# A change to a kernel

A Trainium2 kernel in raw Bass. Each change is traced through the code before it is run; then its result is given, and at the end why.

## The inputs

From the reference program:

~~~python
D_MODEL = 1024
BATCH = 1
SEQ = 512
DEPTH = 1
GRID_W = 64
CTX_LEN = 256
D_MIX = D_MODEL
ML_HEADS = 4
ML_HEAD_DIM = 128
ML_WIDTH = ML_HEADS * ML_HEAD_DIM
HG_HEADS = 4
HG_HEAD_DIM = 128
HG_WIDTH = HG_HEADS * HG_HEAD_DIM
ML_COLS = 4 * ML_WIDTH + 4 * ML_HEADS
HG_COLS = 5 * HG_WIDTH
IN_COLS = ML_COLS + HG_COLS
CONV_W = 3
D_FF = 2816
ML_CHUNK = 64
HG_CHUNK = 32
N_MOD = 6
EPS = 1e-6
F32 = jnp.float32
DEPTH_2 = 2
SB_HEADS = 4
SB_HEAD_DIM = 64
Q_BLOCK = 128
RET_HEADS = 4
RET_QK_DIM = 64
RET_V_DIM = 128
RET_CHUNK = 128
ROPE_BASE = 10000.0
POOL_GROUPS = 4
POOL_GROUP_DIM = 64
POOL_WINDOWS = (2, 4, 8, 16)
N_BRANCHES = 3
SB_W = SB_HEADS * SB_HEAD_DIM
RET_QK_W = RET_HEADS * RET_QK_DIM
RET_V_W = RET_HEADS * RET_V_DIM
POOL_W = POOL_GROUPS * POOL_GROUP_DIM
SPLITS = (SB_W, SB_W, SB_W, RET_QK_W, RET_QK_W, RET_V_W, RET_V_W, POOL_W, N_BRANCHES * D_MODEL)
D_IN = SB_W * 3 + RET_QK_W * 2 + RET_V_W * 2 + POOL_W + N_BRANCHES * D_MODEL
def setup_inputs(seed=0):
    out = dict(first_inputs(seed))
    for name, value in second_inputs(seed + 1).items():
        if name != "x":
            out[name + "_2"] = value
    return out
def setup_inputs(seed=0):
    import zlib
    import numpy as np
    out = dict(_drawn_inputs(seed))
    spreads = {}
    factors = {'mlstm_norm_w': 3.033,
     'hgrn_lb_logits': 8.0,
     'g_ffn1_2': 4.332,
     'pool_scale_2': 23.045,
     'g_ffn2_2': 38.364,
     'g_final_2': 22.72,
     'g_mix_2': 4.499}
    for name, (base, spread) in spreads.items():
        noise = np.random.default_rng([zlib.crc32(name.encode()), seed]).standard_normal(out[name].shape)
        drawn = base * np.exp(spread * noise) if base else spread * noise
        out[name] = __import__('jax').numpy.asarray(drawn.astype(out[name].dtype))
    for name, factor in factors.items():
        out[name] = (out[name] * factor).astype(out[name].dtype)
    return out
~~~

## The kernel

This version passes the check below. Parts that the changes do not touch are left out, as marked.

~~~python
from contextlib import ExitStack
import concourse.bass as bass
import numpy as np
from concourse import mybir
F32 = mybir.dt.float32
F32R = mybir.dt.float32r
U8 = mybir.dt.uint8
ALU = mybir.AluOpType
ACT = mybir.ActivationFunctionType
P = 128
D = 1024
KD = D // P
T = 512
FF = 2816
KF = FF // P
EPS = 1e-6
LAYERS = 2
SLAB = 256
SB_HEADS, SB_DIM = 4, 64
RET_HEADS, RET_DIM = 4, 64
TT = T // P
UP_STEPS = FF // SLAB
# ... lines 23 to 25 left out
PAD = 16
# ... lines 27 to 31 left out
TA = T + CT
TAT = TA // P
GRID = (T // 64, 64)
ML_HEADS, HG_HEADS = 4, 4
# ... lines 36 to 49 left out
OUT1_SLABS = D // SLAB
# ... lines 51 to 56 left out
N_COL = n_col
# ... lines 58 to 75 left out
HG_USE = uses_[0]
OUT1_USE = HG_USE + HG_HEADS
UP1_USE = OUT1_USE + OUT1_SLABS // 2
DOWN1_USE = UP1_USE
BASE_USE = DOWN1_USE + KD // 2
OUT1_AT = 2 + IN1_SLABS
# ... lines 82 to 84 left out
NORMS1 = 4
# ... lines 86 to 91 left out
MIX_SLABS, MIX_USES = 30, 24
SB_USE, FILL_USE, RET_USE, BRANCH_USE = 2, 1, 6, (6, 10)
RET_ORDER = (0, 1, 3, 2)
def build(nc, io):
    with ExitStack() as ctx:
        base = [(nc.sbuf_base + 63) // 64 * 64]
        def place(name, shape, dt, at=None):
            size = int(np.prod(shape[1:])) * (1 if dt == U8 else 4)
            if at is None:
                at = base[0]
                base[0] = (at + size + 63) // 64 * 64
            return nc.alloc_sbuf_tensor_at(name, shape, dt, offset=at)
        def sem(name):
            return ctx.enter_context(nc.semaphore(name))
        x = place("x", [P, KD, T], F32)
        hh = place("hh", [P, KD, T], F32R)
        hl = place("hl", [P, KD, T], F32R)
        raw_at = base[0]
        raw = [place(f"raw{b}", [P, 8, SLAB], F32) for b in range(2)]
        whi = [place(f"whi{b}", [P, 8, SLAB], F32R) for b in range(2)]
        wlo = [place(f"wlo{b}", [P, 8, SLAB], F32R) for b in range(2)]
        modraw = raw + [place(f"modraw{b}", [P, 8, SLAB], F32, raw_at + 4 * 8 * SLAB * b) for b in range(2, 6)]
        arena = base[0]
        TILE = 4 * T
        uh = place("uh", [P, KF, T], F32R)
        ul = place("ul", [P, KF, T], F32R)
        scratch = base[0]
        sil = [place(f"sil{b}", [P, 2, T], F32) for b in range(2)]
        ut = place("ut", [P, 2, T], F32)
        sq = [place(f"sq{b}", [P, T], F32, scratch + b * TILE) for b in range(2)]
        std = place("std", [P, T], F32, scratch + 2 * TILE)
        rstd = place("rstd", [P, T], F32, scratch + 3 * TILE)
        hn = [place(f"hn{b}", [P, T], F32, scratch + (4 + b) * TILE) for b in range(2)]
        ident = place("ident", [P, P], F32)
        ones = place("ones", [P, P], F32)
        eps = place("eps", [P, 1], F32)
        col = place("col", [P, N_COL], F32)
        pad_at = (base[0] + 63) // 64 * 64
# ... lines 130 to 134 left out
        wsc = place("wsc", [P, 3, KD], F32)
# ... lines 136 to 141 left out
        VW = HEAD_DIM + 1
        nought = place("nought", [1, 2 * VW], mybir.dt.bfloat16)
        emt = place("emt", [P, 2, TT, ML_HEADS], F32)
        def tile_at(name, shape, n, dt=F32):
            return place(name, shape, dt, int(arena + n * TILE))
# ... lines 147 to 156 left out
        GI = [tile_at(f"gi{d}", [4, TA], 28.0625 + 1.5 * d) for d in range(2)]
        GF = [tile_at(f"gf{d}", [4, TA], 31.0625 + 1.5 * d) for d in range(2)]
# ... lines 159 to 174 left out
        ym_h = tile_at("ym_h", [P, 4, T], 36, F32R)
        ym_l = tile_at("ym_l", [P, 4, T], 40, F32R)
# ... lines 177 to 197 left out
        yh_h = place("yh_h", [P, HG_HEADS, TA], F32R, scratch)
        yh_l = tile_at("yh_l", [P, HG_HEADS, TA], 30, F32R)
# ... lines 200 to 206 left out
        mrstd = place("mrstd", [P, T], F32, pad_at)
# ... lines 208 to 222 left out
        sp_ = tile_at("sp", [P, LIVE_ALL], 27)
# ... lines 224 to 237 left out
        gates = tile_at("gates", [P, 3, 2, T], 24.5)
        mg = tile_at("mg", [P, 2, T], 8)
# ... lines 240 to 246 stand in the diff
        hi_done, split_done, slab_used = sem("hi_done"), sem("split_done"), sem("slab_used")
        tick, vtick, stick, atick = sem("pool_tick"), sem("dve_tick"), sem("sync_tick"), sem("act_tick")
        pm_free = [sem("pm_free0"), sem("pm_free1")]
        sq_done, sq_added, sq_summed, std_done, rstd_done = sem("sq_done"), sem("sq_added"), sem("sq_summed"), sem("std_done"), sem("rstd_done")
        hn_done, hh_done, hl_done = sem("hn_done"), sem("hh_done"), sem("hl_done")
        hidden_done = sem("hidden_done")
        const_loaded, const_made = sem("const_loaded"), sem("const_made")
        x_loaded, ctx_loaded = sem("x_loaded"), sem("ctx_loaded")
# ... lines 255 to 274 left out
        x_mixed, usilu_done, centred, up_product = sem("x_mixed"), sem("usilu_done"), sem("centred"), sem("up_product")
# ... lines 276 to 279 left out
        z_ready, abs_done, exp_done, ln_done = sem("z_ready"), sem("abs_done"), sem("exp_done"), sem("ln_done")
        sp_done, sp_masked, logw_ready, w_done, w_masked, sb_out = (
            sem("sp_done"), sem("sp_masked"), sem("logw_ready"), sem("w_done"), sem("w_masked"), sem("sb_out"))
        sb_hi = sem("sb_hi")
        win_done, pd_done, pool_out, pool_scaled, pool_hi, pool_done = (
            sem("win_done"), sem("pd_done"), sem("pool_out"), sem("pool_scaled"), sem("pool_hi"), sem("pool_done"))
        s_ready, a_done, ret_out, ret_sq, ret_ss, ret_log, ret_rstd, ret_y = (
            sem("s_ready"), sem("a_done"), sem("ret_out"), sem("ret_sq"), sem("ret_ss"), sem("ret_log"), sem("ret_rstd"),
# ... lines 288 to 294 stand in the diff
            return col[:, COL_AT[name] + at:COL_AT[name] + at + n]
        def mod_col(part, k, ctx_=0):
            return modc[:, KD * part + k, ctx_:ctx_ + 1]
        def live(d, j):
            return slice(P * j, T) if d == 0 else slice(0, P * j + P)
        def ffn_gain(l, f):
# ... lines 301 to 306 stand in the diff
            (r0, r1), (c0, c1) = (((max(0, e - 1), n + min(0, e - 1)) for e, n in zip((tap // 3, tap % 3), GRID)))
            dr, dc = tap // 3 - 1, tap % 3 - 1
            return ap[:, r0:r1, c0:c1], (slice(r0 - dr, r1 - dr), slice(c0 - dc, c1 - dc))
# ... lines 310 to 332 left out
        def ffn_slab(l, f):
            return BASE_SLAB + l * (2 * FFN_SLABS + MIX_SLABS) + f * (FFN_SLABS + MIX_SLABS)
        def ffn_use(l, f):
            return BASE_USE + l * (2 * FFN_USES + MIX_USES) + f * (FFN_USES + MIX_USES)
# ... lines 337 to 348 left out
        def _(sp):
# ... lines 350 to 368 left out
            for i, (name, c0) in enumerate(IN1):
# ... lines 370 to 373 left out
                if name == "gate":
                    src = io["w_in"][0].rearrange("(h k p) n -> h p k n", p=P, h=2)[i - 6][:, :, c0:c0 + P]
                    dst = raw[i % 2][:].rearrange("p k n -> p (k n)")[:, 0:KD // 2 * P].rearrange("p (k n) -> p k n", n=P)
# ... lines 377 to 404 left out
            def ffn(l, f):
# ... lines 406 to 412 left out
                s1 = s0 + 2 * UP_STEPS
                w2v = w2[l].rearrange("(h k p) n -> h p k n", p=P, h=2)
                down_loads(s1, w2v)
            def mix(l):
# ... lines 417 to 423 left out
                with sp.Fori(0, 4) as j:
# ... lines 425 to 430 left out
                    for k0, n, name in ((0, 2, "sb"), (2, 4, "ret"), (6, 2, "pool")):
                        sp.dma_start(raw[1][:, k0:k0 + n, :], slab_view(io[f"w_branch_{name}_2"], l, SLAB * j)).then_inc(raw_loaded[1], 16)
                with sp.Fori(0, 2) as j:
                    for b in range(2):
                        sp.wait_ge(split_done, s0 + 26 + b - 1 + 2 * j)
                        sp.sem_inc(stick, 1)
                        sp.dma_start(raw[b][:], slab_view(io["w_out_2"], l, SLAB * (2 * j + b))).then_inc(raw_loaded[b], 16)
            for l in range(LAYERS):
                ffn(l, 0)
# ... lines 440 to 447 stand in the diff
        def loads_before(l, stage, b):
            n = (BASE_SLAB - 2) // 2 + l * (2 * FFN_SLABS + MIX_SLABS) // 2 + (EXTRA * l if b == 1 else 0)
# ... lines 450 to 455 left out
        def _(pool):
# ... lines 457 to 554 left out
            def up_step(q, j):
                split(UP1_AT + 4 + 2 * j, 0, up_loads + 3 + j)
                hidden_product(q, j)
                split(UP1_AT + 5 + 2 * j, 1, up_loads + 3 + j)
                hidden_low(q, j)
# ... lines 560 to 569 left out
            with pool.Fori(2, KD) as n:
                for b in range(2):
                    split(DOWN1_AT + b + 2 * n, b, down_loads + 1 + n, DOWN_K * P)
            for l in range(LAYERS):
# ... lines 574 to 579 stand in the diff
                    act.wait_ge(sq_added, 8 * n + k - 1)
                nc.scalar.activation(sq[k % 2][:, 0:W], src[:, k, :], ACT.Square).then_inc(sq_done, 1)
        def act_high(k, gain):
            at = bass.ds(k, 1)
            nc.scalar.activation(hh[:, at, :], x[:, at, :], ACT.Copy, scale=col[:, bass.ds(gain + k, 1)]).then_inc(hh_done, 1)
        def act_squares_down(act, n, u1, high=None):
            with act.Fori(0, KD // 2) as j:
                for i in range(2):
                    act.wait_ge(pm_free[i], u1 + 1 + j)
                    if high is not None:
                        act.sem_inc(atick, 1)
                        act_high(2 * j + i, high)
                    act.wait_ge(sq_added, 8 * n + i - 1 + 2 * j)
                    act.sem_inc(atick, 1)
                    nc.scalar.activation(sq[i][:].rearrange("p (o t) -> p o t", o=1), x[:, bass.ds(2 * j + i, 1), :], ACT.Square).then_inc(sq_done, 1)
        def act_root(act, n, W=T, rstd=rstd):
            nc.scalar.preload_act_table_set("natural_log_exp_and_others")
            act.wait_ge(sq_summed, n + 1)
            nc.scalar.activation(rstd[:, 0:W], pa[0][:, 0:W], ACT.Ln, bias=eps[:], scale=1.0 / D).then_inc(std_done, 1)
            act.wait_ge(std_done, n + 1)
            nc.scalar.activation(rstd[:, 0:W], rstd[:, 0:W], ACT.Exp, scale=-0.5).then_inc(rstd_done, 1)
        @block.scalar
        def _(act):
# ... lines 603 to 607 left out
            def norm_h(n, nh, src=x, W=T, hi=hh, shift=None, squares=True):
                if n >= 2:
                    if squares:
                        act_squares(act, n, src, W)
                    act_root(act, n, W)
                for k in range(KD):
                    act.wait_ge(hn_done, 8 * n + k + 1)
                    if shift is None:
                        nc.scalar.activation(hi[:, k, :], hn[k % 2][:, 0:W], ACT.Copy).then_inc(hh_done, 1)
                    else:
                        nc.scalar.activation(hi[:, k, :], hn[k % 2][:, 0:W], ACT.Identity, bias=shift(k)).then_inc(hh_done, 1)
# ... lines 619 to 623 left out
            def first():
# ... lines 625 to 641 left out
                for i in range(4):
# ... lines 643 to 656 left out
                    for t in range(2):
                        act.wait_ge(conv_step, CONV_AT[2 * i + t + 1])
                        dst, w = (mq[:, 2 * i + t, :], T) if i < 2 else (mk[:, 2 * i + t - 4, :], TA)
# ... lines 660 to 678 left out
                for g in range(4):
                    d = g // 2
                    dst = (GI, GF)[g % 2][d]
# ... lines 682 to 767 left out
                for i in range(10, IN1_SLABS):
# ... lines 769 to 775 left out
                    elif name in ("hq", "hg"):
                        dst = hq if name == "hq" else hg
# ... lines 778 to 829 left out
                        head_root(h - 1, pm[0][:, 0, :])
                mod_rest(HG_N - 1)
# ... lines 832 to 841 stand in the diff
                        w = col[:, bass.ds(COL_AT["ffn_conv"] + 2 * KF * 4 + KF * b + i + 2 * j, 1)]
                        if i == 0:
                            act.wait_ge(hidden_done, 2 * j - 1) if not isinstance(j, int) or j > 1 else None
                        else:
                            act.sem_inc(atick, 1)
                        nc.scalar.activation(gated[q][b][:, i, :], up_bank(q, b, i), ACT.Copy, scale=w).then_inc(centred, 1)
# ... lines 848 to 851 left out
                def up_step(q, j):
                    take_centre(q, 0, j)
                    if not isinstance(j, int) or j:
                        hidden_high(1 - q, j - 1)
                    take_centre(q, 1, j)
                    act.wait_ge(conv_step, CONV1 + 16 + 32 * j)
                    nc.scalar.activation(gated[q][0][:], gated[q][0][:], ACT.Silu).then_inc(usilu_done, 1)
                for j in range(3):
                    up_step(j % 2, j)
                with act.Fori(0, (UP_STEPS - 3) // 2) as m:
                    for q in (1, 0):
                        up_step(q, 2 * m + 4 - q)
# ... lines 864 to 887 stand in the diff
                for p in range(2):
                    act.wait_ge(pm_free[p], u0)
                act_root(act, n, rstd=mrstd)
                act.wait_ge(rcol_ready, l + 1)
                nc.scalar.activation(mrcol[:], pa[1][:, 0:TT], ACT.Copy).then_inc(rcol_done, 1)
# ... lines 893 to 958 left out
                for m in range(KD // 2):
                    act.wait_ge(pm_free[m % 2], u0 + BRANCH_USE[m % 2] + 13 + m // 2)
                    for k in (2 * m, 2 * m + 1):
                        act_high(k, ffn_gain(l, 1))
                    for k in (2 * m, 2 * m + 1):
                        act.wait_ge(sq_added, 8 * (n + 1) + k - 1)
                        nc.scalar.activation(sq[k % 2][:], x[:, k, :], ACT.Square).then_inc(sq_done, 1)
            for l in range(LAYERS):
# ... lines 967 to 973 stand in the diff
            if start:
                nc.vector.tensor_copy(acc, sq[0][:, 0:W]).then_inc(sq_added, 1)
            else:
                v.wait_ge(sq_added, done - 1)
                nc.vector.tensor_tensor(acc, acc, sq[i][:, 0:W], ALU.add).then_inc(sq_added, 1)
        def dve_squares(v, n, W=T):
            for k in range(KD):
                dve_square(v, n, k % 2, 8 * n + k + 1, k == 0, W)
        def dve_low(v, n, k, gain):
            v.wait_ge(hh_done, 8 * (n - 1) + 1 + k)
            at = bass.ds(k, 1)
            nc.vector.scalar_tensor_tensor(hl[:, at, :], x[:, at, :], col[:, bass.ds(gain + k, 1)], hh[:, at, :].bitcast(F32),
                                           ALU.mult, ALU.subtract).then_inc(hl_done, 1)
        def dve_down(v, n, s1, add, low=None):
            def pair(j, first):
                for i in range(2):
                    v.wait_ge(slab_used, s1 + 3 + i + 4 * j)
                    add(i, 2 * j + i)
                    if not (first and i == 0):
                        if low is not None:
                            dve_low(v, n, 2 * j + i - 1, low)
                        dve_square(v, n, 1 - i, 8 * n + i + 2 * j, first)
            pair(0, True)
            with v.Fori(1, KD // 2) as j:
                pair(j, False)
            if low is not None:
                dve_low(v, n, KD - 1, low)
                v.sem_inc(hn_done, KD)
            dve_square(v, n, 1, 8 * n + KD)
        def dve_rstd(v, n):
            v.wait_ge(rstd_done, n + 1)
            if n >= 2:
                v.wait_ge(hn_done, 8 * n)
        def dve_norm(v, n, nh, gain, out=None, src=x, W=T, hi=hh, lo=hl, shift=None):
# ... lines 1008 to 1011 left out
            def scaled(k):
                dst = hn[k % 2][:, 0:W] if out is None else out[:, k, :]
# ... lines 1014 to 1031 left out
        def _(v):
# ... lines 1033 to 1280 left out
            def first():
# ... lines 1282 to 1294 left out
                for i, j in enumerate((1, 0)):
                    nc.vector.scalar_tensor_tensor(wsc[:, i, :], modc[:, KD:2 * KD, j], 1.0, cols("norm1", 0, KD), ALU.add, ALU.mult).then_inc(mod_done, 1)
                v.sem_inc(mod_done, 2)
                v.wait_ge(mod_done, 5)
                dve_norm(v, 0, 0, lambda k: wsc[:, 0, k:k + 1], None, cx, CT, ch, cl, lambda k: mod_col(0, k, 1))
                dve_norm(v, 1, 1, lambda k: wsc[:, 1, k:k + 1], shift=lambda k: mod_col(0, k))
                mlstm()
# ... lines 1302 to 1316 stand in the diff
                        for e, tap in enumerate(t_ for t_ in range(9) if t_ != 4):
                            for i in range(2):
                                src, at = tap_views(image(up_bank(q, b, i)), tap)
                                dst = image(gated[q][b][:, i, :])[:, at[0], at[1]]
# ... lines 1321 to 1324 left out
                                w = col[:, bass.ds(COL_AT["ffn_conv"] + 2 * KF * tap + KF * b + i + 2 * j, 1)]
                                nc.vector.scalar_tensor_tensor(dst, src, w, dst, ALU.mult, ALU.add).then_inc(conv_step, 1)
                up_conv(0, 0)
# ... lines 1328 to 1350 stand in the diff
                n = NORMS1 + 3 * l + 2 * f
                dve_rstd(v, n)
# ... lines 1353 to 1359 stand in the diff
                    v.wait_ge(slab_used, s0 + 2 + 2 * j)
                    nc.vector.tensor_tensor(ut[:], pm[1][:], root, ALU.mult).then_inc(pm_free[1], 1)
                    v.wait_ge(pm_free[1], u0 + 1 + j)
                    v.wait_ge(usilu_done, q + 1 + j)
                    nc.vector.tensor_tensor(ut[:], sil[0][:], ut[:], ALU.mult).then_inc(up_product, 1)
                    v.wait_ge(up_product, q + 1 + j)
                    v.sem_inc(vtick, 1)
# ... lines 1367 to 1377 stand in the diff
                    v.wait_ge(pm_free[p], u0)
                nc.vector.memset(wpool[:], 0.0).then_inc(mixc_made, 1)
# ... lines 1380 to 1395 left out
                def fill(i):
# ... lines 1397 to 1402 left out
                    dst = {3: rraw[0][:], 4: rraw[1][:], 7: u[:, :, PAD:], 8: sil[0][:], 9: sil[1][:], 10: gates[:, 0], 11: gates[:, 1], 12: gates[:, 2]}[i]
                    nc.vector.scalar_tensor_tensor(dst, pm[1][:], RET_DIM ** -0.5 if i == 4 else 1.0, root, ALU.mult, ALU.mult).then_inc(pm_free[1], 1)
                def rotate(i):
                    dst = (q_r, k_r)[i]
# ... lines 1407 to 1417 left out
                W = PAD + T
# ... lines 1419 to 1546 left out
                with v.Fori(1, 4) as j:
                    for g in range(3):
                        v.wait_ge(slab_used, s0 + 10 + g + 1 + 4 * j)
                        nc.vector.tensor_tensor(gates[:, g], pm[g % 2][:], root, ALU.mult).then_inc(pm_free[g % 2], 1)
                    merge(j)
                for m in range(KD // 2):
# ... lines 1553 to 1574 stand in the diff
            return nc.tensor.matmul(out, wl, ah, start=False, stop=stop)
        @block.tensor
        def _(pe):
            pe.wait_ge(const_loaded, 16 * 4)
            pe.wait_ge(const_made, 4)
            def norm(n, W=T):
                if n:
# ... lines 1582 to 1587 stand in the diff
                    for i in range(2):
                        c = slice(P * i, P * i + P)
                        last = mm3(pm[use][:, i, :], whi[b][:, k, c], wlo[b][:, k, c], hh[:, k, :], hl[:, k, :], k == 0, k == KD - 1)
                return last
            def slab_t(b, ah, al, use, n):
                for i in range(2):
                    c = slice(P * i, P * i + P)
                    for k in range(KD):
                        last = mm3(pm[use][:, i, :], whi[b][:, k, c], wlo[b][:, k, c], ah[:, k, :], al[:, k, :], k == 0, k == KD - 1)
                return last
            def slab_tok(b, use):
                for t in range(TT):
                    c = slice(P * t, P * t + P)
                    o = pm[use][:, t // 2, SLAB * (t % 2):SLAB * (t % 2) + SLAB]
                    for k in range(KD):
                        nc.tensor.matmul(o, hh[:, k, c], whi[b][:, k, :], start=k == 0, stop=False)
# ... lines 1604 to 1626 stand in the diff
                        pe.wait_ge(pm_free[b], u0 + j)
                        slab_t(b, hh, hl, b, KD).then_inc(slab_used, 1)
                s1, u1 = s0 + 2 * UP_STEPS, u0 + UP_STEPS
                def down(j, first):
                    for b in range(2):
                        for i in range(2):
                            pe.wait_ge(split_done, s1 + 2 * b + i + 1 + 4 * j)
                            if b == 0:
                                pe.wait_ge(pm_free[i], u1 + j)
                            h, o = (a[i][:].rearrange("p k n -> p (k n)") for a in (whi, wlo))
                            for k in range(DOWN_K):
                                if first and i == 0 and (k == 0 or b == 1 and k == DOWN_K - 2):
                                    pe.wait_ge(hidden_done, 1 + hidden - 2 * UP_STEPS + (DOWN_K + 1 if b == 0 else 2 * UP_STEPS - 2 * (k == 0)))
                                c = slice(P * k, P * k + P)
                                last = mm3(pm[i][:, 0, :], h[:, c], o[:, c], uh[:, DOWN_K * b + k, :], ul[:, DOWN_K * b + k, :],
# ... lines 1642 to 1654 stand in the diff
                    for k in range(KD):
                        last = mm3(pa[p][:, CT * i:CT * i + CT], whi[b][:, k, c], wlo[b][:, k, c], ch[:, k, :], cl[:, k, :], k == 0, k == KD - 1)
# ... lines 1657 to 1708 left out
            def mlstm():
# ... lines 1710 to 1752 left out
                def turned(h):
                    pe.wait_ge(ml_unit, h + 1)
                    pe.wait_ge(mb_copied, 2 * min(h + 2, ML_HEADS - 1) + 1)
                    if h:
                        pe.wait_ge(ml_h, h)
                    for t in range(TT):
                        last = nc.tensor.transpose(pa[2][:, P * t:P * t + P], ysum[:, t, :], ident[:])
                    last.then_inc(ml_turned, 1)
# ... lines 1761 to 1858 left out
            def first():
# ... lines 1860 to 1869 left out
                for i in range(11, IN1_SLABS):
                    in1(i)
# ... lines 1872 to 1893 stand in the diff
                    for k in range(KD):
                        if isinstance(j, int) and j == 0 and b == 0:
                            pe.wait_ge(hl_done, 8 * 2 + k + 1)
# ... lines 1897 to 1899 left out
                    last.then_inc(slab_used, 1)
# ... lines 1901 to 1930 left out
            def mix(l):
                s0, u0 = mix_slab(l), mix_use(l)
# ... lines 1933 to 2041 left out
                for m in range(KD // 2):
# ... lines 2043 to 2047 left out
                    else:
                        for k in range(KD):
                            pe.wait_ge(mg_done, 1 + 4 * l + k // 2 + 1)
                            for i in range(2):
                                c = slice(P * i, P * i + P)
                                last = mm3(pm[b][:, i, :], whi[b][:, k, c], wlo[b][:, k, c], mg_h[:, k, :], mg_l[:, k, :], k == 0, k == KD - 1)
                    last.then_inc(slab_used, 1)
            first()
            for l in range(LAYERS):
# ... lines 2057 to 2070 stand in the diff
    j, i = np.meshgrid(np.arange(P), np.arange(P), indexing="xy")
    c["c_trineg"] = -(i >= j).astype(np.float32)
    c["c_onesneg"] = -np.ones((P, P), np.float32)
# ... lines 2074 to 2122 left out
~~~

## The check

Each version is built for the chip and then run in the instruction-level simulator with its race detector on. The run must end, and the outputs must be finite and agree with the reference within bounds. A version can fail by a data race, a semaphore race, a deadlock, NaN or inf, wrong values, a read of memory that it has not written, or a refusal by the build. The simulator fills memory that was never written with NaN and refuses most reads of bytes that still belong to an earlier tile.

## Change 1, to the kernel above

~~~diff
--- before.py
+++ after.py
@@ -240,7 +240,13 @@
         mt = tile_at("mt", [P, 2, T], 10)
         mg_h = tile_at("mg_h", [P, KD, T], 0, F32R)
         mg_l = tile_at("mg_l", [P, KD, T], 36, F32R)
-        uh_f = tile_at("yfin", [P, KD, T], 0)
+        std2 = place("std2", [P, T], F32, scratch + 4 * TILE)
+        epsm = place("epsm", [P, P], F32, pad_at + 2 * TILE)
+        fwg = place("fwg", [P, KD], F32)
+        eps2 = place("eps2", [P, 1], F32)
+        diag = place("diag", [P, KD, P], F32, pad_at)
+        lastsq = [place(f"lastsq{i}", [P, T], F32, scratch + i * TILE) for i in range(2)]
+        ocol = place("ocol", [P, TT], F32)
         pm = [ctx.enter_context(nc.psum_tensor(f"pm{b}", [P, 2, T], F32)) for b in range(2)]
         pa = [ctx.enter_context(nc.psum_tensor(f"pa{b}", [P, T], F32)) for b in range(4)]
         raw_loaded = [sem("raw_loaded0"), sem("raw_loaded1")]
@@ -288,7 +294,10 @@
             sem("ret_y"))
         gr_silu, gr_prod, gr_hi, gr_done = sem("gr_silu"), sem("gr_prod"), sem("gr_hi"), sem("gr_done")
         branch_out, mix_sum, mg_hi, mg_done = sem("branch_out"), sem("mix_sum"), sem("mg_hi"), sem("mg_done")
-        out_tr, out_copied, out_stored = sem("out_tr"), sem("out_copied"), sem("out_stored")
+        out_tr, out_copied, out_stored = sem("out_tr"), [sem(f"out_copied{i}") for i in range(3)], sem("out_stored")
+        first_copied = sem("first_copied")
+        fin_set, fin_made, out_half, x_final = sem("fin_set"), sem("fin_made"), sem("out_half"), sem("x_final")
+        diag_made, tail_sums, tail_log, tail_col = sem("diag_made"), sem("tail_sums"), sem("tail_log"), sem("tail_col")
         GAINS = {"ffn1": COL_AT["g_ffn1"], "mix": COL_AT["g_mix"], "ffn2": COL_AT["g_ffn2"], "final": COL_AT["g_final"],
                  "pool": COL_AT["pool_scale"]}
         def cols(name, at, n=1):
@@ -301,6 +310,13 @@
             return GAINS[f"ffn{f + 1}"] + KD * l
         def next_gain(l, f):
             return GAINS["mix"] + KD * l if f == 0 else ffn_gain(l + 1, 0) if l + 1 < LAYERS else None
+        n_out = NORMS1 + 3 * LAYERS
+        out_bank = [pa[0][:], pa[1][:], pa[2][:], pa[3][:], pm[0][:, 1, :], pm[1][:, 1, :], pm[0][:, 0, :], pm[1][:, 0, :]]
+        OUT_DVE, OUT_ACT = (3, 4, 5, 6, 7), (1, 2)
+        def tokens_of(ap):
+            return ap.rearrange("p (t q) -> p t q", q=P)
+        def out_scale():
+            return ocol[:].rearrange("p (t o) -> p t o", o=1).to_broadcast([P, TT, P])
         def gains(at):
             return lambda k: col[:, at + k:at + k + 1]
         def tap_views(ap, tap):
@@ -440,8 +456,8 @@
                 mix(l)
                 ffn(l, 1)
             ov = io["out"].rearrange("b (t p) (k q) -> p (b t) k q", p=P, q=P)
-            for k in range(KD):
-                sp.wait_ge(out_copied, k + 1)
+            for k, e, n in ((3, 0, 1), (1, 1, 1), (4, 0, 2), (0, 2, 1), (5, 0, 3), (2, 1, 2), (6, 0, 4), (7, 0, 5)):
+                sp.wait_ge(out_copied[e], n)
                 sp.dma_start(ov[:, :, k, :], x[:, k, :].rearrange("p (t q) -> p t q", q=P)).then_inc(out_stored, 16)
             sp.wait_ge(out_stored, 16 * KD)
         EXTRA = 2 * 4
@@ -574,6 +590,9 @@
                 ffn(l, 0)
                 mix(l)
                 ffn(l, 1)
+            pool.wait_ge(tail_col, 1)
+            pool.wait_ge(first_copied, 1)
+            nc.gpsimd.tensor_tensor(tokens_of(x[:, 0, :]), tokens_of(x[:, 0, :]), out_scale(), ALU.mult).then_inc(out_copied[2], 1)
         def act_squares(act, n, src, W):
             for k in range(KD):
                 if 8 * n + k >= 2:
@@ -832,10 +851,22 @@
                 act.wait_ge(pm_free[0], OUT1_USE)
                 head_square(HG_HEADS - 1, hq)
                 head_root(HG_HEADS - 1, pm[0][:, 0, :])
-                act.wait_ge(x_mixed, OUT1_SLABS)
-                for p in range(2):
-                    act.wait_ge(pm_free[p], UP1_USE)
-                norm_h(2, 2, shift=lambda k: mod_col(3, k))
+                nc.scalar.preload_act_table_set("natural_log_exp_and_others")
+                for k in range(KD):
+                    if k % 2:
+                        act.wait_ge(pm_free[k // 2 % 2], OUT1_USE + k // 4 + 1)
+                    else:
+                        act.wait_ge(x_mixed, k // 2 + 1)
+                    act.wait_ge(sq_added, 8 * 2 + k - 1)
+                    nc.scalar.activation(sq[k % 2][:], x[:, k, :], ACT.Square).then_inc(sq_done, 1)
+                act.wait_ge(sq_summed, 3)
+                nc.scalar.activation(rstd[:], pa[0][:], ACT.Ln, bias=eps[:], scale=1.0 / D).then_inc(std_done, 1)
+                act.wait_ge(std_done, 3)
+                act.wait_ge(pm_free[0], UP1_USE)
+                nc.scalar.activation(pm[0][:, 0, :], rstd[:], ACT.Exp, scale=-0.5).then_inc(rstd_done, 1)
+                for k in range(KD):
+                    act.wait_ge(hn_done, 8 * 2 + k + 1)
+                    nc.scalar.activation(hh[:, k, :], pm[1][:, k % 2, :], ACT.Identity, bias=mod_col(3, k)).then_inc(hh_done, 1)
                 def take_centre(q, b, j):
                     act.wait_ge(slab_used, UP1_AT + 1 + b + 2 * j)
                     for i in range(2):
@@ -864,24 +895,51 @@
                 hidden_high((UP_STEPS - 1) % 2, UP_STEPS - 1)
                 for k in range(KD):
                     act.wait_ge(pm_free[k % 4 // 2], DOWN1_USE + 2 * (k // 4) + k % 2 + 1)
-                    act.wait_ge(sq_added, 8 * 3 + k - 1)
-                    nc.scalar.activation(sq[k % 2][:], x[:, k, :], ACT.Square).then_inc(sq_done, 1)
-                act_root(act, 3)
-                n = NORMS1
-                for k in range(KD):
-                    act.wait_ge(hn_done, 8 * (n - 1) + k + 1)
-                    act_high(k, ffn_gain(0, 0))
-                    act.wait_ge(sq_added, 8 * n + k - 1)
-                    nc.scalar.activation(sq[k % 2][:], x[:, k, :], ACT.Square).then_inc(sq_done, 1)
+                    if k == 0:
+                        act.wait_ge(fin_made, 1)
+                    nc.scalar.activation(hh[:, k, :], x[:, k, :], ACT.Copy, scale=fwg[:, k:k + 1]).then_inc(hh_done, 1)
+                    act.wait_ge(sq_added, 8 * 3 + 2 * k - 1)
+                    nc.scalar.activation(sq[0][:], x[:, k, :], ACT.Square).then_inc(sq_done, 1)
+                    act.wait_ge(sq_added, 8 * 3 + 2 * k)
+                    nc.scalar.activation(sq[1][:], x[:, k, :], ACT.Square, scale=cols("final_norm", k)).then_inc(sq_done, 1)
             first()
             def ffn(l, f):
                 s0, u0 = ffn_slab(l, f), ffn_use(l, f)
                 n = NORMS1 + 3 * l + 2 * f
-                act_root(act, n)
+                if l or f:
+                    act_root(act, n)
+                else:
+                    nc.scalar.preload_act_table_set("natural_log_exp_and_others")
+                    act.wait_ge(fin_set, 2)
+                    for i, (dst, bias) in enumerate(((rstd, eps2), (mrstd, eps))):
+                        act.wait_ge(sq_summed, n + i)
+                        nc.scalar.activation(dst[:], pa[1 - i][:], ACT.Ln, bias=bias[:], scale=1.0 / D).then_inc(std_done, 1)
+                        act.wait_ge(std_done, n + i)
+                        nc.scalar.activation(dst[:], dst[:], ACT.Exp, scale=-0.5).then_inc(rstd_done, 1)
                 with act.Fori(0, UP_STEPS) as j:
                     act.wait_ge(pm_free[0], u0 + 1 + j)
                     nc.scalar.activation(sil[0][:], sil[0][:], ACT.Silu).then_inc(usilu_done, 1)
-                act_squares_down(act, n + 1, u0 + UP_STEPS, next_gain(l, f))
+                if next_gain(l, f):
+                    act_squares_down(act, n + 1, u0 + UP_STEPS, next_gain(l, f))
+                    return
+                nc.scalar.preload_act_table_set("natural_log_exp_and_others")
+                for k in range(KD):
+                    act.wait_ge(pm_free[k % 2], u0 + UP_STEPS + 1 + k // 2)
+                    if k == 4:
+                        act.wait_ge(out_tr, 1)
+                        nc.scalar.activation(x[:, 0, :], out_bank[0], ACT.Copy).then_inc(first_copied, 1)
+                    act.wait_ge(sq_added, 8 * n_out + k - 1)
+                    nc.scalar.activation(sq[k % 2][:], x[:, k, :], ACT.Square).then_inc(sq_done, 1)
+                act.wait_ge(tail_sums, 1)
+                nc.scalar.activation(ocol[:], pa[0][:, 0:TT], ACT.Ln, bias=eps[:], scale=1.0 / D).then_inc(tail_log, 1)
+                act.wait_ge(tail_log, 1)
+                nc.scalar.activation(ocol[:], ocol[:], ACT.Exp, scale=-0.5).then_inc(tail_col, 1)
+                act.wait_ge(tail_col, 1)
+                act.wait_ge(out_tr, KD)
+                for k in OUT_ACT:
+                    for t in range(TT):
+                        last = nc.scalar.activation(x[:, k, P * t:P * t + P], out_bank[k][:, P * t:P * t + P], ACT.Copy, scale=ocol[:, t:t + 1])
+                    last.then_inc(out_copied[1], 1)
             def mix(l):
                 s0, u0 = mix_slab(l), mix_use(l)
                 n = NORMS1 + 3 * l + 1
@@ -967,7 +1025,6 @@
                 ffn(l, 0)
                 mix(l)
                 ffn(l, 1)
-            act_root(act, NORMS1 + 3 * LAYERS)
         def dve_square(v, n, i, done, start=False, W=T):
             acc = (std if n else cstd)[:, 0:W]
             v.wait_ge(sq_done, done)
@@ -1302,15 +1359,34 @@
                 hgrn()
                 for i in range(OUT1_SLABS):
                     p = i % 2
-                    v.wait_ge(slab_used, OUT1_AT + i + 1)
                     for t in range(2):
                         k = 2 * i + t
                         if t:
                             v.wait_ge(x_mixed, i + 1)
+                        if t or i < OUT1_SLABS - 1:
+                            v.wait_ge(slab_used, OUT1_AT + i + 1)
+                        else:
+                            v.wait_ge(out_half, 1)
                         nc.vector.scalar_tensor_tensor(x[:, k, :], pm[p][:, t, :], mod_col(2, k), x[:, k, :], ALU.mult, ALU.add).then_inc(
                             pm_free[p] if t else x_mixed, 1)
-                dve_squares(v, 2)
-                dve_norm(v, 2, 2, lambda k: wsc[:, 2, k:k + 1], shift=lambda k: mod_col(3, k))
+                    if i < OUT1_SLABS - 1:
+                        for k in (2 * i, 2 * i + 1):
+                            dve_square(v, 2, k % 2, 8 * 2 + k + 1, k == 0)
+                v.wait_ge(pm_free[1], UP1_USE)
+                v.wait_ge(rstd_done, 3)
+                v.sem_inc(sq_added, 2)
+                def second_low(k):
+                    v.wait_ge(hh_done, 8 * 2 + k + 1)
+                    nc.vector.scalar_tensor_tensor(hl[:, k, :], pm[1][:, k % 2, :], mod_col(3, k), hh[:, k, :].bitcast(F32), ALU.add, ALU.subtract).then_inc(hl_done, 1)
+                for k in range(KD):
+                    if k >= 2:
+                        v.wait_ge(hl_done, 8 * 2 + k - 1)
+                    nc.vector.scalar_tensor_tensor(pm[1][:, k % 2, :], x[:, k, :], wsc[:, 2, k:k + 1], pm[0][:, 0, :], ALU.mult, ALU.mult).then_inc(hn_done, 1)
+                    if k:
+                        v.wait_ge(hn_done, 8 * 2 + k)
+                        second_low(k - 1)
+                v.wait_ge(hn_done, 8 * 2 + KD)
+                second_low(KD - 1)
                 def up_conv(q, j):
                     for b in range(2):
                         c0 = CONV1 + 16 * b + 32 * j
@@ -1328,23 +1404,30 @@
                 with v.Fori(0, (UP_STEPS - 1) // 2) as m:
                     for q in (1, 0):
                         up_conv(q, 2 * m + 2 - q)
+                nc.vector.memset(epsm[:], EPS).then_inc(fin_set, 1)
+                nc.vector.memset(eps2[:], EPS * EPS).then_inc(fin_set, 1)
+                nc.vector.tensor_tensor(fwg[:], cols("final_norm", 0, KD), cols("g_ffn1", 0, KD), ALU.mult).then_inc(fin_made, 1)
+                def first_low(k):
+                    v.wait_ge(hh_done, 8 * 3 + k + 1)
+                    nc.vector.scalar_tensor_tensor(hl[:, k, :], x[:, k, :], fwg[:, k:k + 1], hh[:, k, :].bitcast(F32), ALU.mult, ALU.subtract).then_inc(hl_done, 1)
+                    for i, acc in enumerate((std, std2)):
+                        v.wait_ge(sq_done, 8 * 3 + 2 * k + i + 1)
+                        if k:
+                            v.wait_ge(sq_added, 8 * 3 + 2 * k + i - 1)
+                            nc.vector.tensor_tensor(acc[:], acc[:], sq[i][:], ALU.add).then_inc(sq_added, 1)
+                        else:
+                            nc.vector.tensor_copy(acc[:], sq[i][:]).then_inc(sq_added, 1)
                 for k in range(KD):
                     i, g = k % 4, k // 4
                     v.wait_ge(slab_used, DOWN1_AT + 8 * g + 4 + i + 1)
                     nc.vector.scalar_tensor_tensor(x[:, k, :], pm[i // 2][:, i % 2, :], mod_col(5, k), x[:, k, :], ALU.mult, ALU.add).then_inc(
                         pm_free[i // 2], 1)
-                    if k:
-                        dve_square(v, 3, (k - 1) % 2, 8 * 3 + k, k == 1)
-                dve_square(v, 3, 1, 8 * 3 + KD)
-                n = NORMS1
-                dve_rstd(v, n - 1)
-                for k in range(KD + 1):
-                    if k < KD:
-                        nc.vector.scalar_tensor_tensor(x[:, k, :], x[:, k, :], cols("final_norm", k), rstd[:], ALU.mult, ALU.mult).then_inc(hn_done, 1)
-                    if k:
-                        dve_low(v, n, k - 1, ffn_gain(0, 0))
-                        dve_square(v, n, (k - 1) % 2, 8 * n + k, k == 1)
-                v.sem_inc(hn_done, KD)
+                    if k == 0:
+                        v.wait_ge(fin_made, 1)
+                    else:
+                        first_low(k - 1)
+                first_low(KD - 1)
+                v.sem_inc(hn_done, 2 * KD)
             first()
             def ffn(l, f):
                 s0, u0 = ffn_slab(l, f), ffn_use(l, f)
@@ -1353,7 +1436,7 @@
                 root = rstd[:].rearrange("p (o t) -> p o t", o=1).to_broadcast([P, 2, T])
                 q = UP_STEPS * (1 + 2 * l + f)
                 d0 = 1 + 2 * q
-                with v.Fori(0, UP_STEPS) as j:
+                def up_step(j):
                     v.wait_ge(hidden_done, d0 + 2 * j)
                     v.wait_ge(slab_used, s0 + 1 + 2 * j)
                     nc.vector.tensor_tensor(sil[0][:], pm[0][:], root, ALU.mult).then_inc(pm_free[0], 1)
@@ -1367,11 +1450,31 @@
                     nc.vector.tensor_copy(uh[:, bass.ds(2 * j, 2), :], ut[:]).then_inc(hidden_done, 1)
                     v.wait_ge(hidden_done, d0 + 1 + 2 * j)
                     nc.vector.tensor_tensor(ul[:, bass.ds(2 * j, 2), :], ut[:], uh[:, bass.ds(2 * j, 2), :].bitcast(F32), ALU.subtract).then_inc(hidden_done, 1)
+                up_step(0)
+                if l == 0 and f == 0:
+                    for k in range(KD):
+                        nc.vector.scalar_tensor_tensor(x[:, k, :], x[:, k, :], cols("final_norm", k), mrstd[:], ALU.mult, ALU.mult).then_inc(x_final, 1)
+                    v.wait_ge(x_final, KD)
+                with v.Fori(1, UP_STEPS) as j:
+                    up_step(j)
                 s1, u1 = s0 + 2 * UP_STEPS, u0 + UP_STEPS
                 def add_half(i, k):
                     xs = x[:, bass.ds(k, 1), :]
                     nc.vector.scalar_tensor_tensor(xs, pm[i][:, 0:1, :], 0.5, xs, ALU.mult, ALU.add).then_inc(pm_free[i], 1)
-                dve_down(v, n + 1, s1, add_half, next_gain(l, f))
+                if next_gain(l, f):
+                    dve_down(v, n + 1, s1, add_half, next_gain(l, f))
+                    return
+                for k in range(KD):
+                    nc.vector.tensor_scalar(diag[:, k, :], ident[:], col[:, GAINS["final"] + k:GAINS["final"] + k + 1], 1.0, ALU.mult, ALU.mult).then_inc(diag_made, 1)
+                for k in range(KD):
+                    v.wait_ge(slab_used, s1 + 3 + k % 2 + 4 * (k // 2))
+                    add_half(k % 2, k)
+                    if 1 <= k < KD - 1:
+                        dve_square(v, n_out, (k - 1) % 2, 8 * n_out + k, k == 1)
+                v.wait_ge(tail_col, 1)
+                for k in OUT_DVE:
+                    v.wait_ge(out_tr, k + 1)
+                    nc.vector.tensor_tensor(tokens_of(x[:, k, :]), tokens_of(out_bank[k]), out_scale(), ALU.mult).then_inc(out_copied[0], 1)
             def mix(l):
                 s0, u0 = mix_slab(l), mix_use(l)
                 for p in range(2):
@@ -1553,22 +1656,18 @@
                     v.wait_ge(slab_used, s0 + 27 + m)
                     xs = x[:, 2 * m:2 * m + 2, :]
                     nc.vector.tensor_tensor(xs, xs, pm[m % 2][:], ALU.add).then_inc(pm_free[m % 2], 1)
+                    if m == KD // 2 - 2:
+                        v.wait_ge(pm_free[0], u0 + MIX_USES - 4)
+                        v.sem_inc(pm_free[0], 4)
                     for k in (2 * m, 2 * m + 1):
                         dve_low(v, n + 1, k, ffn_gain(l, 1))
                     for k in (2 * m, 2 * m + 1):
                         dve_square(v, n + 1, k % 2, 8 * (n + 1) + k + 1, k == 0)
                 v.sem_inc(hn_done, KD)
-                v.wait_ge(pm_free[0], u0 + MIX_USES - 4)
-                v.sem_inc(pm_free[0], 4)
             for l in range(LAYERS):
                 ffn(l, 0)
                 mix(l)
                 ffn(l, 1)
-            n = NORMS1 + 3 * LAYERS
-            dve_norm(v, n, n - 1, gains(GAINS["final"]), out=uh_f)
-            for k in range(KD):
-                v.wait_ge(out_tr, k + 1)
-                nc.vector.tensor_copy(x[:, k, :], pa[k % 4][:]).then_inc(out_copied, 1)
         def mm3(out, wh, wl, ah, al, start, stop):
             nc.tensor.matmul(out, wh, ah, start=start, stop=False)
             nc.tensor.matmul(out, wh, al, start=False, stop=False)
@@ -1582,6 +1681,11 @@
                     pe.wait_ge(std_done, n)
                 pe.wait_ge(sq_added, 8 * n + KD)
                 nc.tensor.matmul(pa[0][:, 0:W], ones[:], (std if n else cstd)[:, 0:W], start=True, stop=True).then_inc(sq_summed, 1)
+            def two_norms():
+                pe.wait_ge(sq_added, 8 * NORMS1 + KD)
+                nc.tensor.matmul(pa[1][:], epsm[:], std[:], start=True, stop=False)
+                nc.tensor.matmul(pa[1][:], ones[:], std2[:], start=False, stop=True).then_inc(sq_summed, 1)
+                nc.tensor.matmul(pa[0][:], ones[:], std[:], start=True, stop=True).then_inc(sq_summed, 1)
             def slab_first(b, use, nh):
                 for k in range(KD):
                     pe.wait_ge(hl_done, 8 * nh + k + 1)
@@ -1604,23 +1708,19 @@
                         nc.tensor.matmul(o, hl[:, k, c], whi[b][:, k, :], start=False, stop=False)
                         last = nc.tensor.matmul(o, hh[:, k, c], wlo[b][:, k, :], start=False, stop=k == KD - 1)
                 return last
-            def ffn_products(s0, u0, nh, hidden, after, own):
-                for k0, k1 in ((0, KD - 2), (KD - 2, KD)):
-                    for b in range(2):
-                        if k0 == 0:
-                            pe.wait_ge(split_done, s0 + b + 1)
-                            pe.wait_ge(pm_free[b], u0)
-                        elif b == 0:
-                            pe.wait_ge(hl_done, 8 * nh + KD)
-                            norm(own)
-                        for k in range(k0, k1):
-                            if k0 == 0 and b == 0:
-                                pe.wait_ge(hl_done, 8 * nh + k + 1)
-                            for i in range(2):
-                                c = slice(P * i, P * i + P)
-                                last = mm3(pm[b][:, i, :], whi[b][:, k, c], wlo[b][:, k, c], hh[:, k, :], hl[:, k, :], k == 0, k == KD - 1)
-                        if k1 == KD:
-                            last.then_inc(slab_used, 1)
+            def turned(k):
+                pe.wait_ge(pm_free[k % 2], ffn_use(LAYERS - 1, 1) + UP_STEPS + k // 2 + 1)
+                for t in range(TT):
+                    last = nc.tensor.matmul(out_bank[k][:, P * t:P * t + P], x[:, k, P * t:P * t + P], diag[:, k, :], start=True, stop=True)
+                last.then_inc(out_tr, 1)
+            def ffn_products(s0, u0, nh, hidden, own, tail):
+                pe.wait_ge(split_done, s0 + 1)
+                pe.wait_ge(pm_free[0], u0)
+                slab_first(0, 0, nh).then_inc(slab_used, 1)
+                own()
+                pe.wait_ge(split_done, s0 + 2)
+                pe.wait_ge(pm_free[1], u0)
+                slab_t(1, hh, hl, 1, KD).then_inc(slab_used, 1)
                 with pe.Fori(1, UP_STEPS) as j:
                     for b in range(2):
                         pe.wait_ge(split_done, s0 + b + 1 + 2 * j)
@@ -1642,13 +1742,30 @@
                                            b == 0 and k == 0, b == 1 and k == DOWN_K - 1)
                             last.then_inc(slab_used, 1)
                 down(0, True)
+                if tail:
+                    pe.wait_ge(diag_made, KD)
+                    for j in range(1, KD // 2):
+                        down(j, False)
+                        turned(2 * j - 2)
+                        turned(2 * j - 1)
+                    turned(KD - 2)
+                    pe.wait_ge(first_copied, 1)
+                    nc.tensor.matmul(pa[0][:, 0:TT], nought[:, 0:P], nought[:, 0:TT], start=True, stop=False)
+                    pe.wait_ge(sq_added, 8 * n_out + KD - 2)
+                    for i, acc in enumerate((std, sq[0], sq[1])):
+                        if i:
+                            pe.wait_ge(sq_done, 8 * n_out + KD - 2 + i)
+                        if i == 2:
+                            turned(KD - 1)
+                        for t in range(TT):
+                            last = nc.tensor.matmul(pa[0][:, t:t + 1], acc[:, P * t:P * t + P], ones[:, 0:1], start=False, stop=i == 2 and t == TT - 1)
+                    last.then_inc(tail_sums, 1)
+                    return
                 with pe.Fori(1, KD // 2) as j:
                     down(j, False)
-                if after is not None:
-                    norm(after)
             def ffn(l, f):
                 n = NORMS1 + 3 * l + 2 * f
-                ffn_products(ffn_slab(l, f), ffn_use(l, f), n - 1, 2 * UP_STEPS * (2 + 2 * l + f), None if next_gain(l, f) else n + 1, n)
+                ffn_products(ffn_slab(l, f), ffn_use(l, f), n - 1, 2 * UP_STEPS * (2 + 2 * l + f), lambda: norm(n) if l or f else two_norms(), l == LAYERS - 1 and f == 1)
             def context_t(b, p):
                 for i in range(2):
                     c = slice(P * i, P * i + P)
@@ -1872,22 +1989,35 @@
                 hgrn()
                 pe.wait_ge(t_done, 1)
                 pe.wait_ge(t_std, HG_HEADS)
+                def mixed(i, k, t):
+                    b, c = i % 2, slice(P * t, P * t + P)
+                    yh, yl_ = (ym_h[:, k], ym_l[:, k]) if k < 4 else (yh_h[:, k - 4, 0:T], yh_l[:, k - 4, 0:T])
+                    return mm3(pm[b][:, t, :], whi[b][:, k, c], wlo[b][:, k, c], yh, yl_, k == 0, k == KD - 1)
                 for i in range(OUT1_SLABS):
                     b = i % 2
                     pe.wait_ge(split_done, OUT1_AT + i + 1)
                     pe.wait_ge(pm_free[b], OUT1_USE + i // 2)
+                    if i == OUT1_SLABS - 1:
+                        for t in range(2):
+                            for k in range(KD):
+                                last = mixed(i, k, t)
+                            last.then_inc(slab_used if t else out_half, 1)
+                        continue
                     for k in range(KD):
                         if i == 0 and k >= 3:
                             pe.wait_ge(t_done, k - 2)
                         for t in range(2):
-                            c = slice(P * t, P * t + P)
-                            yh, yl_ = (ym_h[:, k], ym_l[:, k]) if k < 4 else (yh_h[:, k - 4, 0:T], yh_l[:, k - 4, 0:T])
-                            last = mm3(pm[b][:, t, :], whi[b][:, k, c], wlo[b][:, k, c], yh, yl_, k == 0, k == KD - 1)
+                            last = mixed(i, k, t)
                     last.then_inc(slab_used, 1)
-                norm(2)
+                pe.wait_ge(std_done, 2)
+                pe.wait_ge(sq_added, 8 * 2 + KD - 2)
+                nc.tensor.matmul(pa[0][:], ones[:], std[:], start=True, stop=False)
+                for i in range(2):
+                    pe.wait_ge(sq_done, 8 * 2 + KD - 1 + i)
+                    last = nc.tensor.matmul(pa[0][:], ones[:], sq[i][:], start=False, stop=i == 1)
+                last.then_inc(sq_summed, 1)
                 up_products()
                 down_products()
-                norm(3)
             def up_products():
                 def up_slab(q, b, j):
                     pe.wait_ge(split_done, UP1_AT + b + 1 + 2 * j)
@@ -2057,14 +2187,6 @@
                 ffn(l, 0)
                 mix(l)
                 ffn(l, 1)
-            n = NORMS1 + 3 * LAYERS
-            for k in range(KD):
-                pe.wait_ge(hn_done, 8 * n + k + 1)
-                if k >= 4:
-                    pe.wait_ge(out_copied, k - 3)
-                for t in range(TT):
-                    last = nc.tensor.transpose(pa[k % 4][:, P * t:P * t + P], uh_f[:, k, P * t:P * t + P], ident[:])
-                last.then_inc(out_tr, 1)
 def constants():
     c = {}
     c["c_ident"] = np.eye(P, dtype=np.float32)
~~~

### Trace

1. Hunks in order.
- Placement: `uh_f` goes; `std2` (scratch + 4 tiles), `epsm`, `fwg`, `eps2`, `diag` (pad_at), `lastsq`, `ocol` come.
- Semaphores: `out_copied` becomes three; `first_copied`, `fin_set`, `fin_made`, `out_half`, `x_final`, `diag_made` and the `tail_*` set are new.
- Helpers: `out_bank`, `tokens_of`, `out_scale`.
- Sync: the stores go in a new order.
- Pool: multiplies block 0 of x by `ocol`.
- ACT: the norm 2 squares start inside the out1 slabs, its rstd goes to `pm[0][:, 0, :]` and its hn to `pm[1]`. Norms 3 and 4 merge, and a tail is added.
- DVE: matching squares, `first_low`, a peeled `up_step(0)`, the tail, and a moved `pm_free[0]` increment.
- PE: `two_norms`, `turned`, a plain `ffn_products`, `mixed`, and norm 2 accumulated from std, sq[0] and sq[1].

2. Merged norm algebra. With r² = 1/(m+eps), the second norm of x·r·w has factor r·r2 = 1/sqrt(mean(w²x²) + eps·m + eps²). `two_norms` sums `epsm`·std + ones·std2 in pa[1]; ACT's Ln scales by 1/D and adds `eps2` = EPS². This agrees. The plain root goes to `mrstd`, and DVE applies it to x after up_step(0). hl/hh already hold x·w·g, so `root` from rstd is the right factor.

3. Counts across the merge.
- hh_done: norm 2 ends at 24; eight scaled copies bring 32. `first_low` waits 25..32.
- hl_done also reaches 32, and `slab_first(0,0,3)` waits 25..32.
- sq_done and sq_added: 24 + 16 = 40, and PE waits 8*4+8 = 40.
- rstd_done: 3, then 4 and 5; `dve_rstd(4)` waits 5.
- hn_done: 24 + 16 = 40; the wait is for 32.
All are met, with totals equal to the earlier ones.

4. Merged squares, buffer reuse. ACT rewrites sq[0] at k after sq_added >= 23+2k, which is the add of sq[0] for k-1 (24+2(k-1)+1 = 23+2k). sq[1] waits 24+2k, the add of sq[1] for k-1. Both hold. For k=0 the 23 and 24 come from `v.sem_inc(sq_added, 2)`, placed after rstd_done >= 3, hence after PE has read both sq tiles.

5. Norm 2 hn in PSUM. DVE writes pm[1][:, k%2, :] (one 2 KiB bank), with x from SBUF and the root from pm[0], so there is one PSUM tensor input. ACT reads that bank after hn_done 17+k. `second_low(k)` waits hh_done 17+k. The write at k waits hl_done 16+k-1, which is second_low(k-2). A bank is never touched by two engines together. The root write to pm[0] bank 0 waits pm_free[0] >= UP1_USE, after all of out1 use 0.

6. Norm 2 squares, count side. There are four slabs. DVE adds k=0..5 to sq_added 17..22; ACT at k=6 waits 21 and at k=7 waits 22. PE waits 22, then sq_done 23 and 24. There is no cycle: the last slab's x blocks come through `out_half` and slab_used, and k=6 waits x_mixed >= 4.

7. Norm 2 squares, memory side. When may ACT write sq[0], and what occupies those bytes? `sq = ... scratch + b * TILE`, with TILE = 2048 bytes: sq[0] is scratch+0..2047, sq[1] is 2048..4095, std is 4096..6143. Yet `yh_h = place("yh_h", [P, HG_HEADS, TA], F32R, scratch)` begins at scratch as well. CTX_LEN is 256, so TA = 512 + 256 = 768 and a head takes 3072 bytes. Head 0's 0:T is scratch+0..2047, exactly sq[0]. Head 1's 0:T is 3072..5119, across the upper half of sq[1] and the lower half of std. The diff leaves all of these placements alone.

8. Who still reads yh_h then? `mixed(i, k, t)` takes `yh_h[:, k - 4, 0:T]` for k=4..7 in each of the slabs i=0..3. The old ACT code waited `x_mixed, OUT1_SLABS` and both `pm_free[p], UP1_USE` before any square, so every out1 matmul had finished. Both waits were removed from that position. Now at k=0 ACT waits `x_mixed, k // 2 + 1` = 1 and sq_added >= 15 (already 16), then writes sq[0].

9. First trip by hand. PE finishes slab 0, slab_used = OUT1_AT+1. DVE does k=0 and x_mixed = 1. ACT squares x block 0 into sq[0]. PE meanwhile needs split_done OUT1_AT+2 and pm_free[1] >= OUT1_USE for slab 1, and its k=4 matmuls read yh_h head 0 from the same bytes. No semaphore puts PE's reads in slabs 1, 2 or 3 before ACT's write. In fact slab 2 needs pm_free[0] >= OUT1_USE+1, and slab 3 comes later still, while ACT's k=0 needs only x_mixed = 1. DVE's `dve_square(v, 2, 0, 17, True)` copies into std after slab 0, over head 1 (4096..5119), also with slabs 1-3 unread. sq[1] at k=1 does the same after pm_free[0] = OUT1_USE+1.

10. Could another wait close it? ACT's earlier wait `pm_free[0], OUT1_USE` and the head roots precede out1 and order only its start. DVE's waits up to `dve_square` are slab_used OUT1_AT+1, x_mixed 1 and sq_done 17. None covers slab 1. Rebinding of sq or yh_h in omitted lines is not visible; the diff shows neither.

11. Norm 4 two-sum and `up_step(0)`: DVE writes ut, which covers std2, after rstd_done 5, and that follows sq_summed 5, the last matmul of `two_norms`. sil[0] over sq is fine too, as the adds are done.

12. Tail. The first six blocks are squared into std; sq[0] and sq[1] for k=6 and 7 are read directly by PE, matching `KD - 2 + i`. Per-bank transposes: block 0 uses pa[0], and PE zeroes pa[0] after `first_copied`. Blocks 6 and 7 use pm[0][:,0] and pm[1][:,0] after their last pm_free. Pool reads only x and ocol, both SBUF. Store counts: DVE order 3,4,5,6,7 gives 1..5, ACT 1,2 gives 1,2, Pool 1. These match the sync list. `tail_col` is waited by DVE and Pool before reading ocol.

13. Moved `sem_inc(pm_free[0], 4)`: at m=2 it follows a wait for u0+20, and m=2's add is the last on pm[0], so the total is unchanged. ACT's wait at m=2 is in omitted arithmetic that rests on BRANCH_USE (6+13+1 = 20), met at the same value.

14. Weighing. The squares of norm 2 overwrite yh_h heads 0 and 1 while the out1 matmuls of slabs 1-3 still read them, with nothing that puts all those reads before the first square. Wrong values would follow also, but the race detector should meet the unordered write first. The forecast is a data race in SBUF between ACT's (and DVE's) norm 2 scratch and PE's reads of yh_h.

Verdict before the run: it fails with a data race (chance of passing: 7 in 100).

### Result

The version failed with a data race.

~~~text
RaceCondition: Single-core race (core 0)
READ(yh_h_166) without proper synchronization with prior op WRITE(sq0_67) which is Activation instruction #393, but this READ is only synchronized with Activation instructions through #392.
Prior Instruction I-3094 : ACT Activation wait:S[sq_added]>=15 out=[dt.float32@sq0_67_set:[[512, 128], [1, 512]]] in=[dt.float32@x_49_set:[[4096, 128], [1, 512]], 0, 1, 0] func=ActivationFunctionType.Square  update:S[sq_done]++1
Current Instruction I-10909 :  PE Matmult out=[dt.float32@pm1_set:[[1024, 128], [1, 512]]] in=[dt.float32r@yh_h_166_set:[[3072, 128], [1, 512]], dt.float32r@whi1_55_set+1024:[[2048, 128], [1, 128]]] start_tensor_calc=False stop_tensor_calc=False tile_size=(128, 128) tile_position=(0, 0) 
~~~

## Trying a fix

Steps 7 to 9 found this fault. ACT I-3094 is the k=0 square, `sq_added` >= 15, into sq0_67. PE I-10909 reads yh_h_166 for pm1 against whi1, an odd out1 slab. Norm 2 alone needs separate bytes for both squares and the sum; delaying them would lose the overlap. `hl` is likely idle then.

~~~diff
--- before.py
+++ after.py
@@ -246,5 +246,6 @@
         eps2 = place("eps2", [P, 1], F32)
         diag = place("diag", [P, KD, P], F32, pad_at)
-        lastsq = [place(f"lastsq{i}", [P, T], F32, scratch + i * TILE) for i in range(2)]
+        lastsq = [place(f"lastsq{i}", [P, T], F32, raw_at + (i - 8) * TILE) for i in range(2)]
+        laststd = place("laststd", [P, T], F32, raw_at - 6 * TILE)
         ocol = place("ocol", [P, TT], F32)
         pm = [ctx.enter_context(nc.psum_tensor(f"pm{b}", [P, 2, T], F32)) for b in range(2)]
@@ -859,5 +860,5 @@
                         act.wait_ge(x_mixed, k // 2 + 1)
                     act.wait_ge(sq_added, 8 * 2 + k - 1)
-                    nc.scalar.activation(sq[k % 2][:], x[:, k, :], ACT.Square).then_inc(sq_done, 1)
+                    nc.scalar.activation(lastsq[k % 2][:], x[:, k, :], ACT.Square).then_inc(sq_done, 1)
                 act.wait_ge(sq_summed, 3)
                 nc.scalar.activation(rstd[:], pa[0][:], ACT.Ln, bias=eps[:], scale=1.0 / D).then_inc(std_done, 1)
@@ -1027,11 +1028,12 @@
                 ffn(l, 1)
         def dve_square(v, n, i, done, start=False, W=T):
-            acc = (std if n else cstd)[:, 0:W]
+            acc = (laststd if n == 2 else std if n else cstd)[:, 0:W]
+            tiles = lastsq if n == 2 else sq
             v.wait_ge(sq_done, done)
             if start:
-                nc.vector.tensor_copy(acc, sq[0][:, 0:W]).then_inc(sq_added, 1)
+                nc.vector.tensor_copy(acc, tiles[0][:, 0:W]).then_inc(sq_added, 1)
             else:
                 v.wait_ge(sq_added, done - 1)
-                nc.vector.tensor_tensor(acc, acc, sq[i][:, 0:W], ALU.add).then_inc(sq_added, 1)
+                nc.vector.tensor_tensor(acc, acc, tiles[i][:, 0:W], ALU.add).then_inc(sq_added, 1)
         def dve_squares(v, n, W=T):
             for k in range(KD):
@@ -2012,8 +2014,8 @@
                 pe.wait_ge(std_done, 2)
                 pe.wait_ge(sq_added, 8 * 2 + KD - 2)
-                nc.tensor.matmul(pa[0][:], ones[:], std[:], start=True, stop=False)
+                nc.tensor.matmul(pa[0][:], ones[:], laststd[:], start=True, stop=False)
                 for i in range(2):
                     pe.wait_ge(sq_done, 8 * 2 + KD - 1 + i)
-                    last = nc.tensor.matmul(pa[0][:], ones[:], sq[i][:], start=False, stop=i == 1)
+                    last = nc.tensor.matmul(pa[0][:], ones[:], lastsq[i][:], start=False, stop=i == 1)
                 last.then_inc(sq_summed, 1)
                 up_products()
~~~

The three tiles take `hl` blocks 0 to 2, which out1 does not read, and `second_low` refills them only after `rstd_done` 3, hence after PE summed them. No count or allocation total changes. The risk is a left-out user of `hl` bytes that outlives slab 0, or a second race in the merged norms or tail that this one hid. A pass is the likelier end. Chance of passing: 77 in 100.

The patched version passed the check.

The run confirms that moving `sq`, `std` of norm 2 off `yh_h` cures the race in the simulator; the patched version was not run on a chip. No wait is added, and the early squares of the change stay. That `hl` is idle after slab 0 was a guess at left-out lines, which the pass supports. The move of `std` was not tested alone.

## Why change 1 failed

The rule, from the code: where the last reader of a reused byte range and its next writer are on different engines, semaphores must lead from the read to the write, directly or through other engines. Before the change ACT waited `x_mixed, OUT1_SLABS` and both `pm_free[p], UP1_USE` before any square, and DVE ran `dve_squares` after the loop. The Trainium skill, in "Trainium Architecture — The Big Picture", calls unsynchronised concurrent access to the same memory a real hazard, so a chip could read overwritten values too (not run).

The trace in hindsight. The forecast of the trace was right. Step 7 decided it, by laying `sq`, `std` and `yh_h` out in bytes from `scratch`; steps 8 and 9 then found the removed waits and the early write. Step 10 left a rebinding of `sq` or `yh_h` in omitted lines open; the message closes it by naming both tensors as overlapping. Its row of 3072 elements also confirms TA = 768. Step 13 says that ACT's wait at m=2 is in omitted arithmetic, but both `act.wait_ge(pm_free[m % 2], u0 + BRANCH_USE[m % 2] + 13 + m // 2)` and `BRANCH_USE` are printed, and they give the 20 it states; only the earlier `pm_free[0]` increments of the mix are partly left out. The patched version keeps the merged norms, the tail and the moved `pm_free[0]` increment, so those doubts are settled for the simulator only. Step 9's further overlaps, `sq[1]` and `std` with head 1, are not named by the message, but the patched version moves them as well.

To carry over. When a change starts a scratch computation earlier by dropping waits, lay out in bytes every tensor that shares bytes with the scratch, whatever base it is placed from, and find the wait that puts each one's last read before the first early write.
